# A change to a kernel

A Trainium2 kernel in raw Bass. Each change is traced through the code before it is run; then its result is given, and at the end why.

## The inputs

From the reference program:

~~~python
D_MODEL = 2048
BATCH = 1
SEQ = 256
DEPTH = 1
DEC_BATCH = 8
DEC_SEQ = 1
PAST_LEN = 2048
PAGE_SIZE = 128
A_GROUPS = 8
A_GROUP_DIM = D_MODEL // 16
A_WIDTH = A_GROUPS * A_GROUP_DIM
CHUNK = 128
B_HEADS = 8
B_HEAD_K = 128
B_HEAD_V = D_MODEL // 16
B_KW = B_HEADS * B_HEAD_K
B_VW = B_HEADS * B_HEAD_V
HGRN_CHUNK = 64
N_EXPERTS = 16
N_EXPERT_GROUPS = 4
EXPERTS_PER_GROUP = N_EXPERTS // N_EXPERT_GROUPS
TOP_K = 2
D_FF = D_MODEL // 2
ALPHA = (2.0 * DEPTH) ** 0.25
BETA = (8.0 * DEPTH) ** -0.25
LN_EPS = 1e-5
IN_COLS = 2 * A_WIDTH + 2 * B_KW + 2 * B_VW + 2 * D_MODEL
kernel_name = "hybrid_sgu_hgrn2_grouped_moe_deepnorm_step"
_drawn_inputs = setup_inputs
def setup_inputs(seed: int = 0) -> dict:
    key = jax.random.key(seed)
    ks = jax.random.split(key, 24)
    f32 = jnp.float32
    def nrm(k, shape, scale):
        return scale * jax.random.normal(k, shape, f32)
    return {
        "x_prompt": nrm(ks[0], (BATCH, SEQ, D_MODEL), 1.0),
        "x_sample": nrm(ks[1], (DEC_BATCH, DEC_SEQ, D_MODEL), 1.0),
        "state_hgrn": nrm(ks[2], (DEPTH, DEC_BATCH, B_HEADS, B_HEAD_K, B_HEAD_V), 0.5),
        "w_in": nrm(ks[3], (DEPTH, D_MODEL, IN_COLS), D_MODEL ** -0.5),
        "sgu_ln_g": 1.0 + nrm(ks[4], (DEPTH, A_WIDTH), 0.02),
        "sgu_ln_b": nrm(ks[5], (DEPTH, A_WIDTH), 0.02),
        "w_s": nrm(ks[6], (DEPTH, A_GROUPS, CHUNK, CHUNK), CHUNK ** -0.5),
        "b_s": 1.0 + nrm(ks[7], (DEPTH, A_GROUPS, CHUNK), 0.1),
        "lb_logits": nrm(ks[8], (DEPTH, B_KW), 0.5),
        "hgrn_norm_g": 1.0 + nrm(ks[9], (DEPTH, B_VW), 0.02),
        "w_out_a": nrm(ks[10], (DEPTH, A_WIDTH, D_MODEL), BETA * A_WIDTH ** -0.5),
        "w_out_b": nrm(ks[11], (DEPTH, B_VW, D_MODEL), BETA * B_VW ** -0.5),
        "w_o": nrm(ks[12], (DEPTH, D_MODEL, D_MODEL), BETA * D_MODEL ** -0.5),
        "ln1_g": 1.0 + nrm(ks[13], (DEPTH, D_MODEL), 0.02),
        "ln1_b": nrm(ks[14], (DEPTH, D_MODEL), 0.02),
        "router_w": nrm(ks[15], (D_MODEL, N_EXPERTS), D_MODEL ** -0.5),
        "router_b": nrm(ks[16], (N_EXPERTS,), 0.01),
        "w_gate": nrm(ks[17], (DEPTH, N_EXPERTS, D_MODEL, D_FF), D_MODEL ** -0.5),
        "w_up": nrm(ks[18], (DEPTH, N_EXPERTS, D_MODEL, D_FF), D_MODEL ** -0.5),
        "w_down": nrm(ks[19], (DEPTH, N_EXPERTS, D_FF, D_MODEL), BETA * D_FF ** -0.5),
        "ln2_g": 1.0 + nrm(ks[20], (DEPTH, D_MODEL), 0.02),
        "ln2_b": nrm(ks[21], (DEPTH, D_MODEL), 0.02),
    }
def setup_inputs(seed=0):
    import zlib
    import numpy as np
    out = dict(_drawn_inputs(seed))
    spreads = {}
    factors = {'sgu_ln_g': 22.142,
     'sgu_ln_b': 21.312,
     'hgrn_norm_g': 23.339,
     'ln2_g': 23.55,
     'ln2_b': 22.71,
     'router_b': 2.805,
     'b_s': 4.107}
    for name, (base, spread) in spreads.items():
        noise = np.random.default_rng([zlib.crc32(name.encode()), seed]).standard_normal(out[name].shape)
        drawn = base * np.exp(spread * noise) if base else spread * noise
        out[name] = __import__('jax').numpy.asarray(drawn.astype(out[name].dtype))
    for name, factor in factors.items():
        out[name] = (out[name] * factor).astype(out[name].dtype)
    return out
~~~

## The kernel

This version passes the check below. Parts that the changes do not touch are left out, as marked.

~~~python
from contextlib import ExitStack
import numpy as np
import concourse.bass as bass
from concourse import mybir
F32 = mybir.dt.float32
F32R = mybir.dt.float32r
I32 = mybir.dt.int32
ALU = mybir.AluOpType
ACT = mybir.ActivationFunctionType
AX = mybir.AxisListType
P = 128
D = 2048
NP_ = 256
NS = 8
T = NP_ + NS
KD = D // P
H = 8
W = H * P
FF = D // 2
E = 16
EG = 4
# ... lines 22 to 25 left out
NPAIR = E // 2
# ... lines 27 to 29 left out
SLOT = 4096
# ... lines 31 to 37 left out
QW = KD * P
UNITS = 24
# ... lines 40 to 45 stand in the diff
WARM_UP = 15
CUTS = (0, 2, 4, 6, 8, 10, 13, 16)
CHUNKS = len(CUTS) - 1
KEEP_WARM = 20
FIRST = 3
BLK = 32
# ... lines 52 to 62 left out
def build(nc, x_t, w_in, ws_t, w00, b_s, lng, lnb, lbl, normg, state, woa, wob, wo, ln1g, ln1b, rw, rb,
          wg, wu, wd, ln2g, ln2b, y, st_p, st_s, v_s):
    with ExitStack() as ctx:
        def sem(name):
            return ctx.enter_context(nc.semaphore(name))
        HT = H * T
# ... lines 69 to 82 left out
        reg_pk, pk_b = place("reg_pk", [P, 2 * HT])
        reg_qg, qg_b = place("reg_qg", [P, 2 * HT])
        def ring_slot(s):
            return low[:, s, :] if s < 4 else high[:, s - 4, :]
        def by_block(slot):
            return slot.rearrange("p (k n) -> p k n", k=8)
        def slot_of(m):
            return m % 8
# ... lines 91 to 159 left out
        def by_row(rows, tt, c):
            return x1[rows, tt, 1024 * (c // 2):1024 * (c // 2) + 1024].rearrange("t (w p) -> t w p", w=8)[:, :, 64 * (c % 2):64 * (c % 2) + 64]
        def natural(tt, rows, c):
# ... lines 163 to 168 stand in the diff
        ln2_rows = reg_pk[:, KD * P:KD * P + 512]
        pick_swap = reg_pk[:, KD * P + 512:KD * P + 512 + 2 * P + 32]
        ln2q = low[:, 3, 0:1024].rearrange("p (a c) -> p a c", c=512)
        acc = reg_qg[:, 0:2 * D].rearrange("p (a c) -> p a c", c=D)
        xtf = xt[:, :, :].rearrange("p k t -> p (k t)")
        hid = xtf[:, 0:512]
# ... lines 175 to 177 left out
        hidt = xtf[:, 512:1024].rearrange("p (j f s) -> p j f s", j=4, f=2)
        ob = xtf[:, 1024:1024 + D]
        once = {7: xtf[:, 0:SLOT], 9: reg_qg[:, 0:SLOT]}
        shift_rows = xtf[:, 0:2 * P]
        acc_s = xtf[:, 1024 + D:1536 + D]
        pick_t = xtf[:, 1536 + D:1536 + D + 2 * P + 32]
# ... lines 184 to 190 stand in the diff
            a = at[0]
# ... lines 192 to 198 left out
        stat = take(90).rearrange("p (a n s) -> p a n s", a=3, s=6)
        mv = take(3 * 4).rearrange("p (a s) -> p a s", s=4)
        nm = take(3)
# ... lines 202 to 230 left out
        logit, ex, top2, sel, rank, chosen, mask2 = (t3() for _ in range(7))
# ... lines 232 to 254 left out
        psum = [ctx.enter_context(nc.psum_tensor(f"bank{b}", [P, 512], F32)) for b in range(8)]
        x_in = [sem(f"x_in{q}") for q in range(CHUNKS - 1)]; side_in = sem("side_in"); par_in = sem("par_in"); ws_ready = sem("ws_ready"); ln1_in = sem("ln1_in"); router_in = sem("router_in")
        landed = [sem(f"landed{s}") for s in range(8)]; both_landed = x_in[1:5]
        w_used = sem("w_used"); once_in = {7: sem("once_in7"), 9: sem("once_in9")}
# ... lines 259 to 274 left out
        o_sq = sem("o_sq"); n_mm = sem("n_mm"); n_std = sem("n_std")
        upper_free = sem("upper_free"); outs = sem("outs"); vs_out = sem("vs_out")
        h_tr = sem("h_tr"); h_ev = sem("h_ev"); l_var = sem("l_var"); l_std = sem("l_std"); l_shift = sem("l_shift"); x1_ready = sem("x1_ready"); res_mm = sem("res_mm"); res_ev = sem("res_ev")
        rw_ready = sem("rw_ready"); sums_mm = sem("sums_mm"); sums_ready = sem("sums_ready"); raw_mm = sem("raw_mm"); raw_ev = sem("raw_ev"); lg_mm = sem("lg_mm"); r_max = sem("r_max"); r_exp = sem("r_exp")
        sel_ready = sem("sel_ready"); rank_mm = sem("rank_mm"); count_mm = sem("count_mm"); plan_ready = sem("plan_ready")
        picked = sem("picked"); g_mm = sem("g_mm"); g_ev = sem("g_ev")
# ... lines 281 to 287 stand in the diff
        LEVEL_AT = [I0 + 4, V0 + 1, V0 + 5, V0 + 10, V0 + 15, V0 + 18, V0 + 21, V0 + 24]
# ... lines 289 to 299 left out
        def _(sp):
# ... lines 301 to 307 left out
            def weights(experts, m):
                at_col = SLOT * (UNIT_ORDER[m][2] % 2)
                return two_units(experts, m)[:, at_col:at_col + SLOT]
# ... lines 311 to 337 left out
            sp.wait_ge(raw_mm, 1)
            once_unit(7)
            once_unit(9)
            def expert_pair(i, experts, first=False, last=False):
                for m in range(ONCE, SINGLES) if first else ():
                    back = 10 if m < ONCE + 7 else 9 if m < ONCE + 8 else 8
# ... lines 344 to 353 stand in the diff
                    src = wd[experts[1], :, 512 * q:512 * q + 512].rearrange("(k p) n -> p k n", p=P)
                    if m < UNITS - 1:
                        sp.dma_start(by_block(ring_slot(s)), src).then_inc(landed[s], 16)
                    else:
                        sp.dma_start(by_block(ring_slot(s))[:, 0:4, :], src[:, 0:4, :]).then_inc(landed[s], 16)
                        sp.dma_start(by_block(ring_slot(s))[:, 4:8, :], src[:, 4:8, :]).then_inc(half_in, 16)
# ... lines 360 to 362 left out
            expert_pair(NPAIR - 1, (E - 2, E - 1), last=True)
            sp.wait_ge(plan_ready, 1)
# ... lines 365 to 371 stand in the diff
                    expert_pair(j + NPAIR, (e0, e1))
            sp.wait_ge(w_used, pairs * UNITS + ((NPAIR - 1) * UNITS + W_FREE + 20))
# ... lines 374 to 394 stand in the diff
            def link(ins):
                n[0] += 1
                ins.then_inc(pool_chain, 1)
                pool.wait_ge(pool_chain, n[0])
            link(pool.memset(ident[:, :], 0.0))
            link(pool.affine_select(out=ident[:, :], in_=ident[:, :], compare_op=ALU.not_equal, fill=1.0, base=0,
                                    pattern=[[-1, P]], channel_multiplier=1))
            pool.memset(eps, EPS)
            link(pool.memset(mask[:, :, :], 0.0))
            pool.affine_select(out=mask[:, 0, :], in_=mask[:, 0, :], compare_op=ALU.not_equal, fill=1.0, base=0,
                               pattern=[[-1, P]], channel_multiplier=1)
# ... lines 406 to 478 left out
            pool.wait_ge(gemm, N_IN + N_OUT + KD)
# ... lines 480 to 491 stand in the diff
                    pool.dma_start(ln2_rows[32 * c + a:32 * c + a + 1, :], par[512 * c:512 * c + 512].unsqueeze(0)).then_inc(rows_in, 16)
            pool.wait_ge(outs, 16)
            pool.wait_ge(vs_out, 16)
            for a in range(4):
                pool.wait_ge(s_out[a], 16 * 2)
        @block.tensor
        def _(pe):
# ... lines 499 to 732 left out
            def fill(times, bank=psum[1]):
                for _ in range(times):
                    pe.matmul(bank[:, 0:P], ones[:, :], ones[:, :], start=True, stop=True)
# ... lines 736 to 762 left out
            def gather(p, parts):
                pe.wait_ge(picked, p + 1)
# ... lines 765 to 771 stand in the diff
                if first and m < SINGLES:
                    s = first_slot(m) if m < ONCE else refill_slot(m)
# ... lines 774 to 790 stand in the diff
                        mm = pe.matmul(psum[2 * a + part][64 * half:64 * half + 64, :], xg[:, k, CAP * a:CAP * a + CAP],
                                       wt[:, kk, 512 * half:512 * half + 512], start=(k == 0), stop=(k == KD - 1))
                mm.then_inc(w_used, 1)
# ... lines 794 to 808 left out
            def expert(i, a, gathered=True, last=False, first=False, own=False):
                if gathered and a == 0:
                    pe.wait_ge(g_ev, i * 4 + 6)
                for part in range(2):
                    for q in range(2 if a == 1 and part == 0 else 0, 4):
                        if not gathered and part == 0:
                            if q == 0:
                                pe.wait_ge(x1_ready, 3)
                                gather_part(0, 0)
# ... lines 818 to 826 stand in the diff
                        if last and a == 0 and part == 0:
                            residual(q)
            def pick_transposed(i, first=False, last=False):
# ... lines 830 to 841 left out
            def scatter_first(i, done):
                if done == 1:
# ... lines 844 to 846 left out
                    for nn in range(4):
                        half, cols = nn % 2, slice(512 * (nn // 2), 512 * (nn // 2) + 512)
                        rows = slice(64 * half, 64 * half + 64)
                        mm = pe.matmul(psum[6 + half][32 * nn:32 * nn + 32, :], (pick_t, pick_swap)[half][rows, 2 * P:2 * P + 32], ob[rows, cols], start=True, stop=True)
                        if nn >= 2:
                            mm.then_inc(early_mm, 1)
                elif 2 <= done < 6:
                    tt, two = divmod(done - 2, 2)
                    pe.wait_ge(early_ev, 2 * (done - 2) + 1)
# ... lines 856 to 865 stand in the diff
                    pe.wait_ge(res_ev, 4)
                pe.wait_ge(hid_ev, i * 2 + (a + 1))
                pe.wait_ge(ob_act, i * 2 + (a + 1))
                pe.wait_ge(ob_dve, i * 2 + (a + 1))
                for q in range(4):
                    wt = unit(i, UNIT_ORDER.index((a, 2, q)), first, own).rearrange("p (k n) -> p k n", k=2)
                    for kk in range(2):
                        k = 2 * q + kk
                        for nn in range(4):
# ... lines 875 to 902 stand in the diff
                            pe.wait_ge(half_in, 32)
                        for half in range(2):
                            mm = pe.matmul(psum[4 + c % 2][64 * half:64 * half + 64, 0:256], hidt[:, k % 4, k // 4, :],
# ... lines 906 to 908 left out
                    mm.then_inc(w_used, 1)
                scatter_last(i, 3)
# ... lines 911 to 933 stand in the diff
                pe.wait_ge(ob_act, i * 2 + 3)
                pe.wait_ge(ob_dve, i * 2 + 3)
# ... lines 936 to 940 left out
                for b in range(1, N_SC):
                    tt, nn = divmod(b - 1, 4)
# ... lines 943 to 945 left out
            def pair(i, first=False, last=False, own=False):
# ... lines 947 to 959 left out
                else:
# ... lines 961 to 964 left out
                    if own:
                        scatter(i)
            pe.wait_ge(picked, 1)
# ... lines 968 to 1012 stand in the diff
            with pe.If(pairs < 1):
                last_norm(0)
            with pe.Else():
                gather(NPAIR, range(4))
                with pe.Fori(0, pairs) as j:
# ... lines 1018 to 1024 stand in the diff
            n = 0
# ... lines 1026 to 1138 left out
            for r, tt in ((0, 0), (0, 1), (0, 2), (1, 0), (1, 1), (1, 2), (3, 2), (2, 0), (2, 1), (2, 2), (3, 0), (3, 1)):
                m = P if tt < 2 else NS
                out = x1[0:m, tt, 512 * r:512 * r + 512] if r < 2 else by_row(slice(0, m), tt, r)
                bias, scale = nm[0:m, tt:tt + 1], mv[0:m, tt, 3:4]
# ... lines 1143 to 1147 left out
            def pair(i, last=False):
                for a in range(2):
                    act.wait_ge(w_used, i * UNITS + (W_FREE + (8, 20)[a]))
                    if last and a:
                        act.activation(hid, psum[2][:, :], ACT.Silu).then_inc(silu, 1)
# ... lines 1153 to 1176 stand in the diff
            with act.Fori(0, NPAIR - 1) as i:
                pair(i)
            pair(NPAIR - 1, last=True)
            act.wait_ge(plan_ready, 1)
            pairs = act.value_load(plan[0:1, 0:1], min_val=0, max_val=NOVP)
# ... lines 1182 to 1204 stand in the diff
        @block.vector
        def _(dve):
            chain = [0]
            def link(ins):
                chain[0] += 1
                ins.then_inc(dve_chain, 1)
                dve.wait_ge(dve_chain, chain[0])
# ... lines 1212 to 1559 left out
            def plan_end():
                link(dve.tensor_reduce(planf[:, 0:1], nmore, AX.X, ALU.add))
                link(dve.tensor_scalar(evens, ecol[:, 0:NOVP], 2.0, None, ALU.mult))
                link(dve.tensor_tensor(evens, planf[:, 0:1].broadcast_to([P, NOVP]), evens, ALU.is_gt))
                link(dve.tensor_reduce(planf[:, 0:1], evens, AX.X, ALU.add))
                dve.tensor_copy(plan, planf).then_inc(plan_ready, 1)
# ... lines 1566 to 1574 stand in the diff
            def add_first(i):
                dve.wait_ge(early_mm, 2)
                for nn in range(4):
                    rows = slice(32 * nn, 32 * nn + 32)
                    ins = dve.tensor_tensor(acc_s[rows, :], acc_s[rows, :], psum[6 + nn % 2][rows, :], ALU.add)
                ins.then_inc(early_ev, 1)
                for tt in range(2):
                    for nn in range(4):
                        part = acc[:, tt, 512 * nn:512 * nn + 512]
                        dve.wait_ge(early_mm, 2 + 4 * tt + nn + 1)
                        dve.tensor_tensor(part, part, psum[6 + nn % 2][:, :], ALU.add).then_inc(early_ev, 1)
            def add_part(i, c):
                for half in range(2):
                    at_col = 512 * c + 256 * half
                    part = acc[:, :, at_col:at_col + 256]
                    dve.wait_ge(sc_mm, i * N_SC + (2 * c + half + 1))
                    dve.tensor_tensor(part, part, psum[6 + half][:, :].rearrange("p (a n) -> p a n", n=256), ALU.add).then_inc(sc_ev, 1)
            def stats_part(i, tt, c):
                dve.wait_ge(sc_ev, i * N_SC + (2 * c + 2))
                return dve.bn_stats(stat[:, tt, c, :], acc[:, tt, 512 * c:512 * c + 512])
# ... lines 1595 to 1600 stand in the diff
                    dve.tensor_tensor(hid, hid, psum[3][:, :], ALU.mult).then_inc(hid_ready, 1)
                    return
                dve.tensor_tensor(hid_out, hid_out, by_hidden(psum[2 * a + 1][:, :]), ALU.mult).then_inc(hid_ready, 1)
            def result(i, a):
                dve.wait_ge(w_used, i * UNITS + (W_FREE + (14, 24)[a]))
# ... lines 1606 to 1634 left out
            def pair(i, last=False, own=False):
# ... lines 1636 to 1648 left out
                    result(i, 0)
# ... lines 1650 to 1680 stand in the diff
                    if own:
# ... lines 1682 to 1699 left out
            pair(NPAIR - 1, last=True)
# ... lines 1701 to 1751 stand in the diff
                    pair(j + NPAIR, own=True)
                for tt in range(2):
                    for c in range(4):
                        dve.wait_ge(sc_ev, pairs * N_SC + NPAIR * N_SC)
                        ins = dve.bn_stats(stat[:, tt, c, :], acc[:, tt, 512 * c:512 * c + 512])
                ins.then_inc(again, 1)
                dve.wait_ge(again, 1)
# ... lines 1759 to 1767 stand in the diff
    import numpy as np
# ... lines 1769 to 1798 left out
~~~

## The check

Each version is built for the chip and then run in the instruction-level simulator with its race detector on. The run must end, and the outputs must be finite and agree with the reference within bounds. A version can fail by a data race, a semaphore race, a deadlock, NaN or inf, wrong values, a read of memory that it has not written, or a refusal by the build. The simulator fills memory that was never written with NaN and refuses most reads of bytes that still belong to an earlier tile.

## Change 1, to the kernel above

~~~diff
--- before.py
+++ after.py
@@ -40,6 +40,8 @@
 W_FREE = 0
 ONCE = 10
 SINGLES = ONCE + 10
+LAST_SINGLE = 14
+ALONE = (18, 19)
 UNIT_ORDER = [(0, p, q) for p in (0, 1) for q in range(4)] + [(1, 0, 0), (1, 0, 1)] + [(0, 2, q) for q in range(4)] + [(1, p, q) for p in range(3) for q in range(4) if (p, q) not in ((0, 0), (0, 1))]
 LEVELS = 8
 N_SC = 9
@@ -163,6 +165,7 @@
             return by_row(rows, tt, c).rearrange("t w p -> t p w")
         def by_eight(bank):
             return bank.rearrange("t (p w) -> t w p", w=8)
+        twins = reg_pk[:, KD * P + 1536:KD * P + 2048].rearrange("p (n r x) -> p n r x", n=4, r=4)
         xg = reg_pk[:, 0:KD * P].rearrange("p (k s) -> p k s", s=P)
         ln2_gain = low[:, 1, 0:D]
         scaled_acc = low[:, 2, :].rearrange("p (a c) -> p a c", c=D)
@@ -184,7 +187,6 @@
         ident, _ = place("ident", [P, P])
         ones, _ = place("ones", [P, P])
         before = reg_qg[:, 2 * D:2 * D + P]
-        quarter = before
         small, _ = place("small", [P, 648])
         at = [0]
         def take(n):
@@ -281,7 +283,7 @@
         silu = sem("silu"); hid_ready = sem("hid_ready"); hid_tr = sem("hid_tr"); hid_ev = sem("hid_ev")
         ob_act = sem("ob_act"); ob_dve = sem("ob_dve"); weighted = sem("weighted"); pick_tr = sem("pick_tr"); pick_ev = sem("pick_ev")
         sc_mm = sem("sc_mm"); sc_ev = sem("sc_ev")
-        early_mm = sem("early_mm"); early_ev = sem("early_ev"); half_in = x_in[0]; rows_in = sem("rows_in"); gain_mm = sem("gain_mm"); gain_ev = sem("gain_ev"); xg_ready = sem("xg_ready"); shift_ready = sem("shift_ready"); shift_mm = sem("shift_mm"); shift_ev = sem("shift_ev"); rank_two = sem("rank_two"); ya_ready = sem("ya_ready"); ln2q_in = sem("ln2q_in"); quarter_ready = sem("quarter_ready"); s_part = sem("s_part"); s_avg = sem("s_avg"); lob_act = sem("lob_act"); lob_dve = sem("lob_dve"); again = sem("again"); y_ready = sem("y_ready"); ys_ready = sem("ys_ready"); y_out = sem("y_out")
+        early_mm = sem("early_mm"); early_ev = sem("early_ev"); half_in = x_in[0]; rows_in = sem("rows_in"); gain_mm = sem("gain_mm"); gain_ev = sem("gain_ev"); xg_ready = sem("xg_ready"); shift_ready = sem("shift_ready"); shift_mm = sem("shift_mm"); shift_ev = sem("shift_ev"); rank_two = sem("rank_two"); ya_ready = sem("ya_ready"); ln2q_in = sem("ln2q_in"); twin_ready = sem("twin_ready"); s_part = sem("s_part"); s_avg = sem("s_avg"); lob_act = sem("lob_act"); again = sem("again"); y_ready = sem("y_ready"); ys_ready = sem("ys_ready"); y_out = sem("y_out")
         zeroed = sem("zeroed"); dve_chain = sem("dve_chain")
         I0, V0, U0, GA0, GB0 = (start_of(s) for s in ("i", "v", "u", "ga", "gb"))
         DIAG_AT, I_TR_AT, V_TR_AT = I0 + 1, (I0 + 5, V0), (V0 + 4, V0 + 8)
@@ -344,10 +346,18 @@
                     s = refill_slot(m)
                     sp.wait_ge(w_used, W_FREE + m - back + 1)
                     sp.dma_start(ring_slot(s), weights(experts, m)).then_inc(landed[s], 16)
-                for m in range(SINGLES if first else 0, UNITS - 4 if last else UNITS, 2):
+                for m in range(SINGLES if first else 0, LAST_SINGLE if last else UNITS, 2):
                     s = slot_of(m)
+                    if m in ALONE:
+                        for one in ALONE:
+                            sp.wait_ge(w_used, i * UNITS + (W_FREE + one - 7))
+                            sp.dma_start(ring_slot(slot_of(one)), weights(experts, one)).then_inc(landed[slot_of(one)], 16)
+                        continue
                     sp.wait_ge(w_used, i * UNITS + (W_FREE + m - 6))
                     sp.dma_start(two_slots(s), two_units(experts, m)).then_inc(both_landed[s // 2], 16)
+                for m in range(LAST_SINGLE, UNITS - 4) if last else ():
+                    sp.wait_ge(w_used, i * UNITS + (W_FREE + m - 7))
+                    sp.dma_start(ring_slot(slot_of(m)), weights(experts, m)).then_inc(landed[slot_of(m)], 16)
                 for m in range(UNITS - 4, UNITS) if last else ():
                     s, q = slot_of(m), m % 4
                     sp.wait_ge(w_used, i * UNITS + (W_FREE + m - 7))
@@ -365,7 +375,7 @@
             pairs = sp.value_load(plan[0:1, 0:1], min_val=0, max_val=NOVP)
             with sp.If(pairs > 0):
                 sp.wait_ge(gain_ev, 4)
-                sp.wait_ge(xg_ready, 7)
+                sp.wait_ge(xg_ready, 5)
                 with sp.Fori(0, pairs) as j:
                     e0 = sp.value_load(plan[0:1, bass.ds(j * 2 + 1, 1)], min_val=0, max_val=E - 1)
                     e1 = sp.value_load(plan[0:1, bass.ds(j * 2 + 2, 1)], min_val=0, max_val=E - 1)
@@ -374,21 +384,19 @@
             for a, par in enumerate((ln2g, ln2b)):
                 for nn in range(4):
                     sp.dma_start(ln2q[32 * nn:32 * nn + 32, a, :], par[512 * nn:512 * nn + 512].partition_broadcast(32)).then_inc(ln2q_in, 16)
-            def store(tt, c, made):
+            def store(tt, c, made, parts=1):
+                cols = slice(512 * c, 512 * c + 512 * parts)
                 sp.wait_ge(ya_ready if tt else y_ready, made)
-                sp.dma_start(y[P * tt:P * tt + P, 512 * c:512 * c + 512], acc[:, tt, 512 * c:512 * c + 512]).then_inc(y_out, 16)
+                sp.dma_start(y[P * tt:P * tt + P, cols], acc[:, tt, cols]).then_inc(y_out, 16)
             store(0, 0, 1)
-            store(1, 1, 1)
-            store(1, 2, 2)
+            store(1, 0, 2, 2)
             store(0, 1, 2)
-            store(1, 0, 3)
+            store(1, 2, 4, 2)
             store(0, 2, 3)
-            store(0, 3, 4)
-            store(1, 3, 4)
             sp.wait_ge(ys_ready, 1)
             for nn in range(2):
                 sp.dma_start(y[2 * P:2 * P + NS, 512 * nn:512 * nn + 512], acc_s[32 * nn:32 * nn + NS, :]).then_inc(y_out, 16)
-            sp.wait_ge(y_out, 16 * 12)
+            sp.wait_ge(y_out, 16 * 10)
         @block.gpsimd
         def _(pool):
             n = [0]
@@ -480,12 +488,6 @@
             link(pool.memset(before, 1.0))
             pool.affine_select(out=before, in_=before, compare_op=ALU.is_ge, fill=0.0, base=-1,
                                pattern=[[1, P]], channel_multiplier=-1).then_inc(consts, 1)
-            pool.wait_ge(rank_mm, 1)
-            link(pool.memset(quarter, 0.0))
-            for off in range(-3, 4):
-                link(pool.affine_select(out=quarter, in_=quarter, compare_op=ALU.not_equal, fill=0.25, base=32 * off,
-                                        pattern=[[-1, P]], channel_multiplier=1))
-            pool.nop().then_inc(quarter_ready, 1)
             pool.wait_ge(hid_ready, 2 * NPAIR - 1)
             for c in range(4):
                 for a, par in enumerate((ln2g, ln2b)):
@@ -765,7 +767,7 @@
                 pe.wait_ge(pick_ev, p)
                 for r in parts:
                     gather_part(p, r)
-            def unit(i, m, first=False, own=False):
+            def unit(i, m, first=False, own=False, last=False):
                 if first and m in once:
                     pe.wait_ge(once_in[m], 32)
                     return once[m]
@@ -774,17 +776,26 @@
                     pe.wait_ge(landed[s], 16 if m < ONCE else 32 if m < ONCE + 8 else 48)
                     return ring_slot(s)
                 s = slot_of(m)
-                made = (1 if s >= 4 and not own else 0) + m // 8 + 1
+                if m in ALONE and not first:
+                    pe.wait_ge(landed[s], i * 16 + 48)
+                    return ring_slot(s)
+                if last and m >= LAST_SINGLE:
+                    pe.wait_ge(landed[s], 48)
+                    return ring_slot(s)
+                made = (1 if s >= 4 else 0) + m // 8 + 1
+                if own:
+                    made -= (1, 0, 1, 2)[s // 2]
+                doubles = 2 if s // 2 == 1 else 3
                 if first:
                     pe.wait_ge(both_landed[s // 2], 16 * 2)
                 else:
-                    pe.wait_ge(both_landed[s // 2], i * 48 + (16 * (made + 1) - 48))
+                    pe.wait_ge(both_landed[s // 2], i * (16 * doubles) + 16 * (made + 1 - doubles))
                 return ring_slot(s)
             def column_unit(m):
-                pe.wait_ge(landed[slot_of(m)], 16 * 3)
+                pe.wait_ge(landed[slot_of(m)], 64 if m >= UNITS - 2 else 48)
                 return by_block(ring_slot(slot_of(m)))
-            def gate_or_up(i, a, part, q, first, own=False):
-                wt = unit(i, UNIT_ORDER.index((a, part, q)), first, own).rearrange("p (k n) -> p k n", k=4)
+            def gate_or_up(i, a, part, q, first, own=False, last=False):
+                wt = unit(i, UNIT_ORDER.index((a, part, q)), first, own, last).rearrange("p (k n) -> p k n", k=4)
                 for kk in range(4):
                     k = 4 * q + kk
                     for half in range(2):
@@ -818,9 +829,12 @@
                                 pe.wait_ge(x1_ready, 7)
                                 gather_part(0, 1)
                             pe.wait_ge(g_ev, 3 + q)
-                        gate_or_up(i, a, part, q, first, own)
+                        gate_or_up(i, a, part, q, first, own, last)
                         if last and a:
                             scatter_first(i, 4 * part + q - 1)
+                            if 4 * part + q == UNITS - 18:
+                                pe.wait_ge(rows_in, 16 * 8)
+                                gain_out((0, 1)).then_inc(gain_mm, 1)
                         if not gathered and part == 0 and q < 2:
                             pe.wait_ge(x1_ready, 12)
                             gather_part(0, q + 2)
@@ -856,10 +870,10 @@
                     for half in range(2):
                         rows = slice(64 * half, 64 * half + 64)
                         pe.matmul(psum[6 + half][:, :], (pick_t, pick_swap)[half][rows, P * tt:P * tt + P], ob[rows, 512 * two:512 * two + 512], start=True, stop=True).then_inc(early_mm, 1)
-            def hid_transposed(i, a):
+            def hid_transposed(i, a, bank=None):
                 pe.wait_ge(hid_ready, i * 2 + (a + 1))
                 for j in range(4):
-                    mm = pe.transpose(psum[2 * a][:, P * j:P * (j + 1)], hid[:, P * j:P * (j + 1)], ident[:, :])
+                    mm = pe.transpose(psum[2 * a if bank is None else bank][:, P * j:P * (j + 1)], hid[:, P * j:P * (j + 1)], ident[:, :])
                 mm.then_inc(hid_tr, 1)
             def down(i, a, gathered_next=True, first=False, own=False):
                 if a == 0 and not gathered_next:
@@ -875,28 +889,29 @@
                             mm = pe.matmul(psum[4 + nn // 2][64 * (nn % 2):64 * (nn % 2) + 64, :], hidt[:, k % 4, k // 4, :],
                                            wt[:, kk, 512 * nn:512 * nn + 512], start=(k == 0), stop=(k == 7))
                     mm.then_inc(w_used, 1)
-            def gain_out():
-                for c in range(4):
+            def gain_out(parts=range(4)):
+                for c in parts:
                     rows = slice(32 * c, 32 * c + 2)
                     mm = pe.matmul(psum[c if c < 2 else 4 + c][:, :], ident[rows, 32 * c:32 * c + 1].broadcast_to([2, P]), ln2_rows[rows, :], start=True, stop=True)
                 return mm
             def down_last(i):
-                pe.wait_ge(rows_in, 16 * 8)
                 pe.wait_ge(pick_ev, i + 1)
                 pe.wait_ge(early_ev, 9)
-                gain_out().then_inc(gain_mm, 1)
+                gain_out((2, 3)).then_inc(gain_mm, 1)
+                pe.wait_ge(gain_ev, 2)
+                for half in range(2):
+                    pe.matmul(psum[half][:, 0:256], ident[:, :], acc_s[:, 256 * half:256 * half + 256], start=True, stop=False)
                 pe.wait_ge(ob_act, i * 2 + 2)
                 pe.wait_ge(ob_dve, i * 2 + 2)
                 fill(1, psum[5])
-                hid_transposed(i, 1)
-                fill(2, psum[5])
+                hid_transposed(i, 1, 4)
+                for half in range(2):
+                    at_col = 1536 + 256 * half
+                    pe.matmul(psum[2 + half][:, :].rearrange("p (a n) -> p a n", n=256), ident[:, :], acc[:, :, at_col:at_col + 256], start=True, stop=False)
                 pe.wait_ge(hid_ev, i * 2 + 2)
-                pe.wait_ge(ob_act, i * 2 + 2)
-                pe.wait_ge(ob_dve, i * 2 + 2)
                 for c in range(4):
                     if c >= 2:
                         pe.wait_ge(lob_act, c - 1)
-                        pe.wait_ge(lob_dve, c - 1)
                     wt = column_unit(20 + c)
                     for k in range(8):
                         if c == 3 and k == 4:
@@ -911,23 +926,21 @@
                 for nn in range(4):
                     for half, chosen in enumerate((pick_swap, pick_t)):
                         rows = slice(64 * half, 64 * half + 64)
-                        mm = pe.matmul(psum[4 + half][32 * nn:32 * nn + 32, 0:256], chosen[rows, 2 * P:2 * P + 32], ob[rows, 256 * nn:256 * nn + 256], start=True, stop=True)
+                        mm = pe.matmul(psum[half][32 * nn:32 * nn + 32, 0:256], chosen[rows, 2 * P:2 * P + 32], ob[rows, 256 * nn:256 * nn + 256], start=False, stop=True)
                 mm.then_inc(sc_mm, 1)
             def scatter_last(i, c):
                 if c < 3:
                     pe.wait_ge(lob_act, c + 1)
-                    pe.wait_ge(lob_dve, c + 1)
                 else:
                     pe.wait_ge(ob_act, i * 2 + 3)
-                    pe.wait_ge(ob_dve, i * 2 + 3)
                 if c == 0:
                     pe.wait_ge(gain_ev, 4)
-                if c:
+                if 0 < c < 3:
                     pe.wait_ge(sc_ev, i * N_SC + 2 * c)
                 for tt in range(2):
                     for half, chosen in enumerate((pick_swap, pick_t)):
                         rows = slice(64 * half, 64 * half + 64)
-                        mm = pe.matmul(psum[6 + half][:, 256 * tt:256 * tt + 256], chosen[rows, P * tt:P * tt + P], ob[rows, 256 * c:256 * c + 256], start=True, stop=True)
+                        mm = pe.matmul(psum[(6 if c < 3 else 2) + half][:, 256 * tt:256 * tt + 256], chosen[rows, P * tt:P * tt + P], ob[rows, 256 * c:256 * c + 256], start=(c < 3), stop=(c < 3 or tt == 1))
                         if tt:
                             mm.then_inc(sc_mm, 1)
             def scatter(i):
@@ -968,45 +981,49 @@
             pair(0, first=True)
             with pe.Fori(1, NPAIR - 1) as i:
                 pair(i)
-            def sample_average(n):
-                pe.wait_ge(s_part, n + 1)
-                pe.matmul(psum[0][:, n:n + 1], quarter, mv[:, 2, n:n + 1], start=True, stop=True).then_inc(s_avg, 1)
-            def norm_bank(tt, c):
-                return psum[(0, 1, 2, 4)[c] if tt == 0 else (3, 6, 7, 5)[c]]
-            def carried(c, ready):
-                pe.wait_ge(xg_ready, ready)
-                pe.matmul(norm_bank(1, c)[:, :], ident[:, :], scaled_acc[:, 1, 512 * c:512 * c + 512], start=True, stop=False)
-            def shifted(tt, c):
+            def sample_stats():
+                pe.wait_ge(twin_ready, 1)
+                pe.wait_ge(s_part, 1)
+                for nn in range(4):
+                    mm = pe.matmul(psum[5][:, 12 * nn:12 * nn + 12], twins[:, nn, :, :].rearrange("p r x -> p (r x)"),
+                                   stat[:, 2, 0:2, :].rearrange("p n s -> p (n s)"), start=True, stop=True)
+                mm.then_inc(s_avg, 1)
+            def carried(tt, c, bank):
+                pe.matmul(psum[bank][:, :], ident[:, :], scaled_acc[:, tt, 512 * c:512 * c + 512], start=True, stop=False)
+            def shifted(tt, c, bank):
                 rows = slice(32 * c, 32 * c + 2)
-                pe.matmul(norm_bank(tt, c)[:, :], shift_rows[rows, P * tt:P * tt + P], ln2_rows[rows, :], start=(tt == 0), stop=True).then_inc(rank_two, 1)
+                pe.matmul(psum[bank][:, :], shift_rows[rows, P * tt:P * tt + P], ln2_rows[rows, :], start=(tt == 0 and c < 3), stop=True).then_inc(rank_two, 1)
             def last_norm(made):
-                carried(0, made + 2)
-                pe.wait_ge(sc_ev, (NPAIR - 1) * N_SC + 8)
-                carried(1, made + 4)
-                carried(2, made + 5)
-                fill(5)
+                pe.wait_ge(sc_ev, (NPAIR - 1) * N_SC + 6)
+                pe.wait_ge(xg_ready, made + 2)
+                carried(1, 0, 6)
+                pe.wait_ge(xg_ready, made + 4)
+                carried(1, 1, 7)
+                fill(8, psum[5])
                 pe.wait_ge(shift_ready, 1)
                 for tt in range(2):
-                    coef = stat[:, 0, 4, 0:2] if tt == 0 else mv[:, 1, 0:3:2]
                     for c in range(4):
-                        mm = pe.matmul(psum[0][32 * c:32 * c + 2, P * tt:P * tt + P], coef, ident[:, :], start=True, stop=True)
+                        coef = nm[:, 0:2] if tt == 0 and c < 3 else mv[:, tt, 0:3:2]
+                        mm = pe.matmul(psum[4][32 * c:32 * c + 2, P * tt:P * tt + P], coef, ident[:, :], start=True, stop=True)
                 mm.then_inc(shift_mm, 1)
-                fill(2)
+                fill(1, psum[5])
+                sample_stats()
                 pe.wait_ge(shift_ev, 1)
-                shifted(0, 0)
-                shifted(1, 1)
-                shifted(1, 2)
-                pe.wait_ge(sc_ev, NPAIR * N_SC)
-                shifted(0, 3)
-                shifted(1, 0)
-                shifted(0, 1)
-                shifted(0, 2)
-                pe.wait_ge(quarter_ready, 1)
-                pe.wait_ge(y_ready, 1)
-                sample_average(0)
-                carried(3, made + 7)
-                sample_average(1)
-                shifted(1, 3)
+                shifted(0, 0, 4)
+                shifted(1, 0, 6)
+                pe.wait_ge(l_var, 4)
+                shifted(0, 1, 5)
+                shifted(1, 1, 7)
+                pe.wait_ge(xg_ready, made + 7)
+                carried(1, 2, 3)
+                shifted(1, 2, 3)
+                shifted(0, 2, 2)
+                pe.wait_ge(ya_ready, 1)
+                carried(1, 3, 6)
+                shifted(1, 3, 6)
+                pe.wait_ge(ya_ready, 2)
+                carried(0, 3, 7)
+                shifted(0, 3, 7)
             pe.wait_ge(plan_ready, 1)
             pairs = pe.value_load(plan[0:1, 0:1], min_val=0, max_val=NOVP)
             pair(NPAIR - 1, last=True)
@@ -1018,7 +1035,7 @@
                     pair(j + NPAIR, own=True)
                 pe.wait_ge(sc_ev, pairs * N_SC + NPAIR * N_SC)
                 gain_out().then_inc(gain_mm, 1)
-                last_norm(7)
+                last_norm(5)
         @block.scalar
         def _(act):
             evac_of = {}
@@ -1153,24 +1170,27 @@
                     else:
                         act.activation(hid_out, by_hidden(psum[2 * a][:, :]), ACT.Silu).then_inc(silu, 1)
                     act.wait_ge(hid_tr, i * 2 + (a + 1))
-                    act.copy(hidt.rearrange("p j f s -> p (j f s)"), psum[2 * a][:, :]).then_inc(hid_ev, 1)
+                    act.copy(hidt.rearrange("p j f s -> p (j f s)"), psum[4 if last and a else 2 * a][:, :]).then_inc(hid_ev, 1)
                     if a == 0:
                         act.wait_ge(pick_tr, i + 1)
                         if last:
                             act.copy(pick_swap, psum[6][:, 0:2 * P + 32])
                         act.copy(pick_t, psum[7][:, 0:2 * P + 32]).then_inc(pick_ev, 1)
                     if last and a:
-                        act.wait_ge(gain_mm, 1)
-                        for c in range(4):
+                        act.wait_ge(gain_mm, 2)
+                        for c in range(2, 4):
                             act.copy(ln2_gain[:, 512 * c:512 * c + 512], psum[c if c < 2 else 4 + c][:, :]).then_inc(gain_ev, 1)
                         act.activation(spare[:, 2:3], eps, ACT.Sqrt)
                         for c in range(4):
                             act.wait_ge(w_used, i * UNITS + (W_FREE + 20 + c + 1))
-                            act.copy(ob[0:64, 256 * c:256 * c + 256], psum[4 + c % 2][0:64, 0:256]).then_inc(lob_act if c < 3 else ob_act, 1)
+                            act.copy(ob[:, 256 * c:256 * c + 256], psum[4 + c % 2][:, 0:256]).then_inc(lob_act if c < 3 else ob_act, 1)
                     else:
                         act.wait_ge(w_used, i * UNITS + (W_FREE + (14, 24)[a]))
                         if last:
                             act.copy(ob[:, 0:512], psum[4][:, :]).then_inc(ob_act, 1)
+                            act.wait_ge(gain_mm, 1)
+                            for c in range(2):
+                                act.copy(ln2_gain[:, 512 * c:512 * c + 512], psum[c][:, :]).then_inc(gain_ev, 1)
                         else:
                             act.copy(ob[64 * a:64 * a + 64, 0:512], psum[4][0:64, :])
                             act.copy(ob[64 * a:64 * a + 64, 512:1024], psum[4][64:128, :]).then_inc(ob_act, 1)
@@ -1182,23 +1202,26 @@
             with act.If(pairs > 0):
                 with act.Fori(0, pairs) as j:
                     pair(j + NPAIR)
-                act.wait_ge(gain_mm, 2)
+                act.wait_ge(gain_mm, 3)
                 for c in range(4):
                     act.copy(ln2_gain[:, 512 * c:512 * c + 512], psum[c if c < 2 else 4 + c][:, :]).then_inc(gain_ev, 1)
                 act.wait_ge(again, 3)
             act.wait_ge(l_var, 3)
             act.activation(mv[:, 0:2, 2], mv[:, 0:2, 1], ACT.Sqrt, bias=eps).then_inc(l_std, 1)
             act.wait_ge(shift_mm, 1)
-            act.copy(shift_rows[0:98, :], psum[0][0:98, 0:2 * P]).then_inc(shift_ev, 1)
-            def scaled(c, made):
+            act.copy(shift_rows[0:98, :], psum[4][0:98, 0:2 * P]).then_inc(shift_ev, 1)
+            def scaled(tt, c, bank, made):
                 act.wait_ge(rank_two, made)
-                act.activation(acc[:, 1, 512 * c:512 * c + 512], psum[(3, 6, 7, 5)[c]][:, :], ACT.Identity, scale=mv[:, 1, 3:4]).then_inc(ya_ready, 1)
-            scaled(1, 2)
-            scaled(2, 3)
-            scaled(0, 5)
+                act.activation(acc[:, tt, 512 * c:512 * c + 512], psum[bank][:, :], ACT.Identity, scale=mv[:, tt, 3:4]).then_inc(ya_ready, 1)
+            scaled(1, 0, 6, 2)
+            scaled(1, 1, 7, 4)
             act.wait_ge(l_var, 4)
             act.activation(mv[:, 2, 2:3], mv[:, 2, 1:2], ACT.Sqrt, bias=eps).then_inc(l_std, 1)
-            scaled(3, 8)
+            scaled(1, 2, 3, 5)
+            scaled(1, 3, 6, 7)
+            scaled(0, 3, 7, 8)
+            act.wait_ge(ya_ready, 5)
+            act.dma_start(y[0:P, 1536:2048], acc[:, 0, 1536:2048]).then_inc(y_out, 16)
             act.wait_ge(ys_ready, 1)
             for nn in range(2, 4):
                 act.dma_start(y[2 * P:2 * P + NS, 512 * nn:512 * nn + 512], acc_s[32 * nn:32 * nn + NS, :]).then_inc(y_out, 16)
@@ -1566,9 +1589,6 @@
             def weigh(p):
                 dve.tensor_tensor(pick[:, :, :, :], pick[:, :, :, :], wt_at[:, :, bass.ds(p * 2, 2)].unsqueeze(3).broadcast_to([P, 3, 2, CAP]),
                                   ALU.mult).then_inc(weighted, 1)
-            def out_part(i, c):
-                dve.wait_ge(w_used, i * UNITS + (W_FREE + 20 + c + 1))
-                dve.tensor_copy(ob[64:128, 256 * c:256 * c + 256], psum[4 + c % 2][64:128, 0:256]).then_inc(lob_dve if c < 3 else ob_dve, 1)
             def result_first(i):
                 dve.wait_ge(w_used, i * UNITS + (W_FREE + 14))
                 dve.tensor_copy(ob[:, 512:1024], psum[5][:, :]).then_inc(ob_dve, 1)
@@ -1595,6 +1615,11 @@
             def gain_part(tt, c):
                 cols = slice(512 * c, 512 * c + 512)
                 dve.tensor_tensor(scaled_acc[:, tt, cols], acc[:, tt, cols], ln2_gain[:, cols], ALU.mult).then_inc(xg_ready, 1)
+            def last_bank(half):
+                return psum[2 + half][:, :].rearrange("p (a n) -> p a n", n=256)
+            def gain_last(half, own):
+                cols = slice(1536 + 256 * half, 1792 + 256 * half)
+                dve.tensor_tensor(scaled_acc[:, :, cols], last_bank(half) if own else acc[:, :, cols], ln2_gain[:, cols].unsqueeze(1).broadcast_to([P, 2, 256]), ALU.mult).then_inc(xg_ready, 1)
             def hidden(i, a, last=False):
                 dve.wait_ge(silu, i * 2 + (a + 1))
                 if last:
@@ -1650,31 +1675,26 @@
                 hidden(i, 1, last)
                 if last:
                     dve.wait_ge(early_ev, N_SC)
-                    dve.memset(stat[:, 0, 4, 1:2], 1.0)
-                    out_part(i, 0)
-                    for c in range(4):
+                    dve.memset(nm[:, 1:2], 1.0)
+                    for c in range(3):
                         add_part(i, c)
-                        ins = stats_part(i, 0, c)
-                        if c < 3:
+                        stats_part(i, 0, c)
+                        stats_part(i, 1, c)
+                        if c == 0:
                             dve.wait_ge(gain_ev, 4)
                         if c < 2:
-                            out_part(i, c + 1)
-                            stats_part(i, 1, c)
                             gain_part(0, c)
-                            gain_part(1, c)
-                        elif c == 2:
-                            dve.wait_ge(sc_ev, i * N_SC + 2 * c + 2)
-                            gain_part(1, c)
-                            out_part(i, c + 1)
-                            stats_part(i, 1, c)
-                            gain_part(0, c)
-                        else:
-                            link(stats_part(i, 1, c))
+                        gain_part(1, c)
+                    for half in range(2):
+                        dve.wait_ge(sc_mm, i * N_SC + (7 + half))
+                        for tt in range(2):
+                            ins = dve.bn_stats(stat[:, tt, 3 + half, :], last_bank(half)[:, tt, :])
+                    dve.sem_inc(ob_dve, 1)
+                    link(ins)
                     for tt in range(2):
-                        dve.bn_aggr(mv[:, tt, 0:2], stat[:, tt, 0:4, :].rearrange("p n s -> p (n s)")).then_inc(l_var, 1)
+                        dve.bn_aggr(mv[:, tt, 0:2], stat[:, tt, :, :].rearrange("p n s -> p (n s)")).then_inc(l_var, 1)
                     dve.wait_ge(l_var, 3)
-                    dve.tensor_scalar(mv[:, 1, 0:1], mv[:, 1, 0:1], -1.0, None, ALU.mult)
-                    gain_part(1, 3)
+                    dve.tensor_scalar(mv[:, 0:2, 0], mv[:, 0:2, 0], -1.0, None, ALU.mult)
                 else:
                     take_gathered(i + 1)
                     result(i, 1)
@@ -1701,51 +1721,53 @@
             dve.wait_ge(plan_ready, 1)
             pairs = dve.value_load(plan[0:1, 0:1], min_val=0, max_val=NOVP)
             ms = mv[:, 2, :]
-            def sample_add():
-                dve.wait_ge(sc_mm, NPAIR * N_SC)
-                dve.tensor_tensor(acc_s[:, 0:256], acc_s[:, 0:256], psum[4][:, 0:256], ALU.add)
-                dve.tensor_tensor(acc_s[:, 256:512], acc_s[:, 256:512], psum[5][:, 0:256], ALU.add).then_inc(sc_ev, 1)
             def scaled(c, made):
                 cols = slice(512 * c, 512 * c + 512)
                 dve.wait_ge(rank_two, made)
-                dve.scalar_tensor_tensor(out=acc[:, 0, cols], in0=scaled_acc[:, 0, cols], scalar=mv[:, 0, 3:4], in1=psum[(0, 1, 2, 4)[c]][:, :],
+                dve.scalar_tensor_tensor(out=acc[:, 0, cols], in0=scaled_acc[:, 0, cols], scalar=mv[:, 0, 3:4], in1=psum[(4, 5, 2)[c]][:, :],
                                          op0=ALU.mult, op1=ALU.add).then_inc(y_ready, 1)
+            def sample_half(half, own):
+                return psum[half][:, 0:256] if own else acc_s[:, 256 * half:256 * half + 256]
             def last_norm(own):
+                made = 0 if own else 5
                 dve.wait_ge(l_std, 2)
                 link(dve.reciprocal(mv[:, 0:2, 3], mv[:, 0:2, 2]))
-                dve.scalar_tensor_tensor(out=stat[:, 0, 4, 0:1], in0=mv[:, 0, 0:1], scalar=-1.0, in1=mv[:, 0, 3:4], op0=ALU.mult, op1=ALU.mult).then_inc(shift_ready, 1)
+                dve.tensor_tensor(nm[:, 0:1], mv[:, 0, 0:1], mv[:, 0, 3:4], ALU.mult).then_inc(shift_ready, 1)
                 if own:
-                    sample_add()
-                    dve.wait_ge(sc_ev, NPAIR * N_SC)
+                    dve.wait_ge(sc_mm, NPAIR * N_SC)
                 else:
                     dve.wait_ge(sc_ev, pairs * N_SC + NPAIR * N_SC)
-                link(dve.bn_stats(stat[:, 2, 0, :], acc_s))
-                dve.bn_aggr(ms[:, 0:2], stat[:, 2, 0, :]).then_inc(s_part, 1)
-                gain_part(0, 3)
-                dve.wait_ge(xg_ready, 8 if own else 15)
+                for half in range(2):
+                    ins = dve.bn_stats(stat[:, 2, half, :], sample_half(half, own))
+                ins.then_inc(s_part, 1)
+                for half in range(2):
+                    gain_last(half, own)
+                dve.wait_ge(s_avg, 1)
+                dve.bn_aggr(ms[:, 0:2], psum[5][:, 0:48]).then_inc(l_var, 1)
                 scaled(0, 1)
-                scaled(1, 6)
-                dve.wait_ge(s_part, 1)
-                dve.wait_ge(s_avg, 1)
-                link(dve.tensor_tensor(ms[:, 2:3], ms[:, 0:1], psum[0][:, 0:1], ALU.subtract))
-                link(dve.tensor_tensor(ms[:, 2:3], ms[:, 2:3], ms[:, 2:3], ALU.mult))
-                dve.tensor_tensor(ms[:, 1:2], ms[:, 1:2], ms[:, 2:3], ALU.add).then_inc(s_part, 1)
-                scaled(2, 7)
-                scaled(3, 4)
-                dve.wait_ge(s_avg, 2)
-                dve.tensor_copy(ms[:, 0:1], psum[0][:, 0:1])
-                dve.tensor_copy(ms[:, 1:2], psum[0][:, 1:2]).then_inc(l_var, 1)
+                scaled(1, 3)
+                gain_part(0, 2)
                 dve.wait_ge(l_std, 3)
                 link(dve.reciprocal(ms[:, 3:4], ms[:, 2:3]))
                 dve.wait_ge(ln2q_in, 16 * 8)
-                link(dve.scalar_tensor_tensor(out=acc_s, in0=acc_s, scalar=ms[:, 0:1], in1=ln2q[:, 0, :], op0=ALU.subtract, op1=ALU.mult))
+                for half in range(2):
+                    cols = slice(256 * half, 256 * half + 256)
+                    ins = dve.scalar_tensor_tensor(out=acc_s[:, cols], in0=sample_half(half, own), scalar=ms[:, 0:1], in1=ln2q[:, 0, cols], op0=ALU.subtract, op1=ALU.mult)
+                link(ins)
                 dve.scalar_tensor_tensor(out=acc_s, in0=acc_s, scalar=ms[:, 3:4], in1=ln2q[:, 1, :], op0=ALU.mult, op1=ALU.add).then_inc(ys_ready, 1)
+                dve.wait_ge(xg_ready, made + 8)
+                scaled(2, 6)
             so_far = chain[0]
             with dve.If(pairs < 1):
                 last_norm(True)
             with dve.Else():
                 chain[0] = so_far
-                sample_add()
+                dve.wait_ge(sc_mm, NPAIR * N_SC)
+                for half in range(2):
+                    at_col = 1536 + 256 * half
+                    dve.tensor_copy(acc[:, :, at_col:at_col + 256], last_bank(half)).then_inc(sc_ev, 1)
+                dve.tensor_copy(acc_s[:, 0:256], psum[0][:, 0:256])
+                dve.tensor_copy(acc_s[:, 256:512], psum[1][:, 0:256]).then_inc(sc_ev, 1)
                 choose(NPAIR)
                 take_gathered(NPAIR)
                 with dve.Fori(0, pairs) as j:
@@ -1759,9 +1781,9 @@
                 for tt in range(2):
                     dve.bn_aggr(mv[:, tt, 0:2], stat[:, tt, 0:4, :].rearrange("p n s -> p (n s)")).then_inc(again, 1)
                 dve.wait_ge(again, 3)
-                dve.tensor_scalar(mv[:, 1, 0:1], mv[:, 1, 0:1], -1.0, None, ALU.mult)
+                dve.tensor_scalar(mv[:, 0:2, 0], mv[:, 0:2, 0], -1.0, None, ALU.mult)
                 dve.wait_ge(gain_ev, 8)
-                for tt, c in ((0, 0), (1, 0), (0, 1), (1, 1), (1, 2), (0, 2), (1, 3)):
+                for tt, c in ((0, 0), (1, 0), (0, 1), (1, 1), (1, 2)):
                     gain_part(tt, c)
                 last_norm(False)
 def kernel(**inputs):
~~~

### Trace

1. Hunks in order.
- Constants `LAST_SINGLE = 14`, `ALONE = (18, 19)`.
- New view `twins` in `reg_pk`, columns KD*P+1536 to KD*P+2048. The name `quarter` is removed.
- Semaphores: `twin_ready` added; `quarter_ready` and `lob_dve` dropped.
- SP: units 18, 19 load alone on `landed[2]`, `landed[3]`; units 14 to 19 of the last pair load alone; `xg_ready` wait 7 to 5; stores regrouped, `y_out` total 160.
- Pool: the block that built `quarter` and incremented `quarter_ready` is removed.
- PE: `unit` and `column_unit` counts; `gain_out` split in two; `acc_s` and part of `acc` seeded into banks 0 to 3; hidden transpose in bank 4; last scatter in banks 2, 3; `sample_stats`; new `last_norm`.
- ACT: copies whole `ob` banks, gains in two halves, `scaled` for five tiles, one y DMA.
- DVE: `out_part` gone, `last_bank`, `gain_last`, statistics from PSUM, sample norm from aggregated statistics, copies in the `Else` arm.

2. Ring counts. The waits on w_used (unit 20 overwrites slots 4, 5 after `m - 6` = 14) place unit m in slot m % 8. Slots 2 and 3 should hold `landed` = 48 after the first pair (the body of `refill_slot` is left out), the others 32. Pair 1, unit 18: the wait is 1*16+48 = 64, and 48+16 = 64. Pair 7: 160, from 48+6*16+16 = 160. Units 14, 15 (slots 6, 7) and 16, 17 (slots 0, 1) go from 32 to 48, which is the wait. Units 20, 21 reach 48; units 22, 23 reach 64, as `column_unit` asks. The overwrite wait `m - 7` covers unit m-8.

3. Double loads. `both_landed = x_in[1:5]` starts at 16. Pair 1, m=0: 48+16*(1+1-3) = 32 = 16+16. m=2: 32+0 = 32. m=4: made 2, 48, from 16+16 (first pair) +16. Middle pair 2, m=2: 64 = 16+32+16. After pair 7 the totals are 336, 240, 352, 336. Own pair 8: m=0 waits 384-32 = 352 = 336+16; m=2 waits 256 = 240+16; m=4 waits 368 = 352+16; m=6 waits 352 = 336+16. `landed[2]` waits 176 = 160+16. All agree.

4. Is `gain_out((0, 1))` early? It runs at `4 * part + q == 6`, that is after unit 18 (part 1, q 2). It writes banks 0 and 1, whose readers finished with `hid_ready` and `hid_ev` of a=0, which the PE waited for. ACT then writes `ln2_gain` in slot 1; unit 17 in slot 1 was read by earlier matmuls, and the Trainium skill (TensorE) says matmuls complete in program order. `rows_in` needs `hid_ready` 15, which is a=0 of pair 7, so there is no cycle. ACT blocks on `gain_mm` 1 only after its `ob_act` increment, which is what `scatter_first` could need. Closed.

5. Seeded accumulation. `psum[half][:, 0:256]` is started with `ident` times `acc_s` after `gain_ev` 2; the sample scatter adds per quadrant with `start=False`. The full write set the bits, and by the Trainium skill's PSUM page, with the float32 matmuls and transposes here, only a later start in that bank and quadrant clears them. `fill` uses bank 5 there and the transpose bank 4, so nothing clears them. Could a NaN row of `acc_s` spread? The removed code contracted `mv[:, 2, n]` over all partitions with zeros in `quarter`, so all rows were already finite. Banks 2 and 3 are seeded after `hid_ready` 16, which follows their ACT and DVE readers. The last scatter raises `sc_mm` 7 after bank 2 and 8 after bank 3, and DVE waits 7+half.

6. Copies of `ob`. ACT now takes all 128 rows; `lob_act` c-1 guards banks 4, 5 for c>=2. `ob_act` 17 guards the c=3 scatter. `dve.sem_inc(ob_dve, 1)` keeps the count at 17 for own pairs; whether a builder method of that name exists is not shown in the printed lines. In the `Else` arm, `sc_ev` is 6+2+1 = 9 for the pair, as `N_SC` wants. The arm's bank copies precede `choose(NPAIR)` on DVE, and the PE's `gather` waits on `picked`.

7. The final norm up to `shift_mm`. `xg_ready` reaches 2, 4, 5 after c = 0, 1, 2, then 7 and 8. `carried(1, 0, 6)` follows `sc_ev` 69, when DVE has read banks 6 and 7. Coefficients: `mv[..., 0]` is now -mean, `nm[:, 0]` is -mean/std, `nm[:, 1]` is 1; the others use [-mean, std] and are scaled by 1/std. Both forms give the norm. Bank 4 rows 0 to 97 were written by the c=2 projection, so the ACT copy reads nothing unwritten.

8. `sample_stats()` opens with `pe.wait_ge(twin_ready, 1)` and reads `twins[:, nn, :, :]`. Who increments `twin_ready`? The declaration and this wait are its only appearances in the diff. The name is new, so no unchanged line, left out or not, can use it. The Pool hunk goes from 12 lines to 6: it removes the `quarter` build and `pool.nop().then_inc(quarter_ready, 1)` and adds nothing. The semaphore therefore stays 0.

9. Could another name stand for it? The new code has `twin_ready = sem("twin_ready")`, its own semaphore, not an alias such as `half_in = x_in[0]`. The same holds for the bytes: nothing in the diff writes `twins` under that name. The columns overlap no printed write: `ln2_rows` ends at KD*P+512 and `pick_swap` at KD*P+800. An unwritten read would follow, but the wait comes first and is never met.

10. Consequence. Both arms call `last_norm`, so the PE stops in `sample_stats` on every path. `shifted(0, 0, 4)` is never issued, and `rank_two` stays 0. DVE issues its statistics and `gain_last`, then stops at `dve.wait_ge(s_avg, 1)`. ACT copies `shift_rows` and stops at `act.wait_ge(rank_two, 2)`. SP stops at the first `y_ready` wait. No engine left running can raise `twin_ready`.

11. Remaining places. `y_out`: SP stores five times plus two sample rows, ACT one plus two, 10 in all, 160, matching the wait. `stat` has five groups (90 = 3*5*6), and all five are filled for `bn_aggr`. No earlier ordering fault shows in steps 2 to 7.

12. Weighing. The missing increment of `twin_ready` is certain on every schedule and arrives before the unwritten `twins` could be read. Forecast: the kernel hangs with the PE waiting on `twin_ready`. The residual doubt is a build refusal or an earlier race on lines left out.

Verdict before the run: it deadlocks (chance of passing: 2 in 100).

### Result

The version deadlocked.

~~~text
DeadlockException: Deadlock detected!
simulate(): machine quiescent with 16 timeline(s) still parked — deadlock:
  core 0 I-11414: parked on SemWait { wait: SyncWait { sync_type: semaphore, id: 247, ant_name: Some("s_avg"), wait_mode: sem_ge_imm, wait_value: Some(1), wait_reg: None }, receive_overhead_ns: 7 }
  core 0 I-11649: parked on SemWait { wait: SyncWait { sync_type: semaphore, id: 96, ant_name: Some("barrier_Pool_Activation_PE_DVE_SP_gather"), wait_mode: sem_ge_imm, wait_value: Some(4), wait_reg: None }, receive_overhead_ns: 8 }
  core 0 I-607: parked on SemWait { wait: SyncWait { sync_type: semaphore, id: 250, ant_name: Some("y_ready"), wait_mode: sem_ge_imm, wait_value: Some(1), wait_reg: None }, receive_overhead_ns: 0 }
  core 0 I-8490: parked on SemWait { wait: SyncWait { sync_type: semaphore, id: 245, ant_name: Some("twin_ready"), wait_mode: sem_ge_imm, wait_value: Some(1), wait_reg: None }, receive_overhead_ns: 12 }
  core 0 I-9823: parked on SemWait { wait: SyncWait { sync_type: semaphore, id: 242, ant_name: Some("rank_two"), wait_mode: sem_ge_imm, wait_value: Some(2), wait_reg: None }, receive_overhead_ns: 8 }
[cut]
~~~

## Trying a fix

Steps 8 to 10 found this fault: I-8490 is parked on `twin_ready` at 1, which nothing increments, so `s_avg`, `rank_two` and `y_ready` (I-11414, I-9823, I-607) stay short. With the PE's wait on `twin_ready` kept, a repair must both write `twins`, row 32*nn+x to every r, and raise `twin_ready`.

~~~diff
--- before.py
+++ after.py
@@ -497,4 +497,5 @@
             for a in range(4):
                 pool.wait_ge(s_out[a], 16 * 2)
+            pool.tensor_copy(twins, ident[:, :].rearrange("p (n x) -> p n x", n=4).unsqueeze(2).broadcast_to([P, 4, 4, 32])).then_inc(twin_ready, 1)
         @block.tensor
         def _(pe):
~~~

One Pool copy fills all 512 columns of `twins` from the finished `ident`; its completion raises `twin_ready` to the awaited 1. It follows `hid_ready` 15 and Pool's output waits, so earlier users of `reg_pk` are likely done. Remaining risks are a left-out user of those columns, a refusal of the broadcast pattern, and the sample norm and final tiles, which the hang kept from running. The later bank and `rank_two` counts agree, which favours a pass. Chance of passing: 77 in 100.

The patched version passed the check.

The pass confirms that the copy of `ident` and its increment cure the fault and that the final norm runs through on the arm that the run took. One hunk did both, so neither half was proven alone, and the patched version was not run on a chip. The copy also waits for `outs`, `vs_out` and `s_out`, an order the printed lines do not show to be needed. That earlier users were done rests on left-out lines.

## Why change 1 failed

The rule comes from the code: a wait for at least a count ends only when some instruction's increments reach it. Before the change, `pool.nop().then_inc(quarter_ready, 1)` followed the lines that built `quarter`, so the PE's wait could be met and the bytes were written. Both were lost together, so a bare increment would not have been enough.

A chip would hang too: the Trainium skill's page on debugging hangs lists an unsatisfiable semaphore wait as a cause (not run on a chip).

The trace in hindsight. The forecast was right. Step 8 decided it, by finding one declaration, one wait and no increment, and step 10 gave the chain of stalls that the message showed. Step 6's doubt about `dve.sem_inc` is settled, since the program was built and the patched version passed. Step 2 rested on the left-out `refill_slot`, and step 5's finite rows of `acc_s` on an inference from the removed code. Steps 9 and 12 go too far in calling `twins` unwritten memory: it is a view of `reg_pk`, whose earlier writers may stand in left-out lines, so the printed code shows only that nothing puts the new pattern there.

To carry over. When a change replaces a buffer and its ready semaphore by new names, list the instructions that write the new buffer's bytes and those whose increments bring the new semaphore to the awaited count. Where a hunk removes the old producer and no other line raises the new semaphore, the new wait stays unmet.
